# A change to a kernel

A Trainium2 kernel in Tile. Each change is traced through the code before it is run; then its result is given, and at the end why.

## The inputs

From the reference program:

~~~python
D_MODEL = 1024
BATCH = 1
SEQ = 1024
DEPTH = 2
HEAD_DIM = 64
N_A_LAYERS = DEPTH // 2
N_B_LAYERS = DEPTH - N_A_LAYERS
MAIN_W = (3 * D_MODEL) // 4
DIFF_HEADS = MAIN_W // (2 * HEAD_DIM)
DIFF_W = DIFF_HEADS * 2 * HEAD_DIM
SB_HEADS = MAIN_W // HEAD_DIM
SB_W = SB_HEADS * HEAD_DIM
MEM_HEADS = 4
MEM_LEN = 256
MEM_W = D_MODEL - MAIN_W
MEM_HEAD_DIM = MEM_W // MEM_HEADS
MIX_W = DIFF_W + MEM_W
A_IN = 3 * DIFF_W + MEM_W + MIX_W
B_IN = SB_W + MEM_W + MIX_W
ROPE_DIM = HEAD_DIM // 4
ROPE_THETA = 500000.0
BLOCK = 128
EPS = 1e-6
kernel_name = "yoco_diffattn_stickbreak_memory_hybrid"
_drawn_inputs = setup_inputs
def setup_inputs(seed: int = 0) -> dict:
    key = jax.random.key(seed)
    ks = jax.random.split(key, 24)
    nrm = lambda k, shape: jax.random.normal(k, shape, jnp.float32)
    gain = lambda k, shape: 1.0 + 0.02 * nrm(k, shape)
    s_in = D_MODEL ** -0.5
    return {
        "x": nrm(ks[0], (BATCH, SEQ, D_MODEL)),
        "mem": nrm(ks[1], (BATCH, MEM_LEN, D_MODEL)),
        "positions": jnp.broadcast_to(jnp.arange(SEQ, dtype=jnp.int32), (BATCH, SEQ)),
        "a_norm": gain(ks[2], (N_A_LAYERS, D_MODEL)),
        "a_w_in": nrm(ks[3], (N_A_LAYERS, D_MODEL, A_IN)) * s_in,
        "a_q_norm": gain(ks[4], (N_A_LAYERS, HEAD_DIM)),
        "a_k_norm": gain(ks[5], (N_A_LAYERS, HEAD_DIM)),
        "a_lambda_q1": 0.1 * nrm(ks[6], (N_A_LAYERS, HEAD_DIM)),
        "a_lambda_k1": 0.1 * nrm(ks[7], (N_A_LAYERS, HEAD_DIM)),
        "a_lambda_q2": 0.1 * nrm(ks[8], (N_A_LAYERS, HEAD_DIM)),
        "a_lambda_k2": 0.1 * nrm(ks[9], (N_A_LAYERS, HEAD_DIM)),
        "a_subln": gain(ks[10], (N_A_LAYERS, 2 * HEAD_DIM)),
        "a_w_out": nrm(ks[11], (N_A_LAYERS, MIX_W, D_MODEL)) * (MIX_W ** -0.5),
        "kv_norm": gain(ks[12], (D_MODEL,)),
        "w_kv_shared": nrm(ks[13], (D_MODEL, 2 * SB_W)) * s_in,
        "b_norm": gain(ks[14], (N_B_LAYERS, D_MODEL)),
        "b_w_in": nrm(ks[15], (N_B_LAYERS, D_MODEL, B_IN)) * s_in,
        "b_w_out": nrm(ks[16], (N_B_LAYERS, MIX_W, D_MODEL)) * (MIX_W ** -0.5),
        "mem_norm": gain(ks[17], (DEPTH, D_MODEL)),
        "mem_w_kv": nrm(ks[18], (DEPTH, D_MODEL, 2 * MEM_W)) * s_in,
        "mem_q_norm": gain(ks[19], (DEPTH, MEM_HEAD_DIM)),
        "mem_k_norm": gain(ks[20], (DEPTH, MEM_HEAD_DIM)),
    }
def setup_inputs(seed=0):
    import zlib
    import numpy as np
    out = dict(_drawn_inputs(seed))
    spreads = {}
    factors = {'a_norm': 3.328,
     'a_q_norm': 7.348,
     'a_k_norm': 6.316,
     'a_lambda_q1': 5.236,
     'a_lambda_k2': 8.0,
     'a_subln': 6.139,
     'kv_norm': 8.0,
     'b_norm': 8.0,
     'mem_norm': 8.0,
     'mem_q_norm': 8.0,
     'mem_k_norm': 8.0}
    for name, (base, spread) in spreads.items():
        noise = np.random.default_rng([zlib.crc32(name.encode()), seed]).standard_normal(out[name].shape)
        drawn = base * np.exp(spread * noise) if base else spread * noise
        out[name] = __import__('jax').numpy.asarray(drawn.astype(out[name].dtype))
    for name, factor in factors.items():
        out[name] = (out[name] * factor).astype(out[name].dtype)
    return out
~~~

## The kernel

This version passes the check below. Parts that the changes do not touch are left out, as marked.

~~~python
from contextlib import ExitStack
import concourse.bass as bass
import concourse.tile as tile
from concourse import mybir
from concourse._compat import with_exitstack
from concourse.masks import make_identity
F32 = mybir.dt.float32
F32R = mybir.dt.float32r
BF16 = mybir.dt.bfloat16
AF = mybir.ActivationFunctionType
ALU = mybir.AluOpType
AX = mybir.AxisListType
PSUM = bass.MemoryType.PSUM
EPS = 1e-6
LAMBDA_INIT = 0.2
NEG = -1e30
HP = 150
NH = 6
TWO_PI = 6.283185307179586476925286766559
GA, GKV, GB, GM, GS = 0, 8, 16, 24, 40
def _parts(value, bits, n):
    import math
    out = []
    for _ in range(n):
        m, e = math.frexp(value)
        q = math.ldexp(math.floor(m * 2 ** bits), e - bits)
        out.append(q)
        value -= q
        if value <= 0.0:
            break
    return out
@with_exitstack
def trunk(ctx: ExitStack, tc: tile.TileContext, xT, memT, pos, gains, vecs, wA, wAm, wAg, wAo,
          wB, wBm, wBg, wBo, wM, invf, out):
    nc = tc.nc
    P = 128
    V, S, G, T = nc.vector, nc.scalar, nc.gpsimd, nc.tensor
    cst = ctx.enter_context(tc.tile_pool(name="cst", bufs=1))
    hp = ctx.enter_context(tc.tile_pool(name="hp", bufs=2))
    wp = ctx.enter_context(tc.tile_pool(name="wp", bufs=11))
    rawp = ctx.enter_context(tc.tile_pool(name="rawp", bufs=4))
    kp = ctx.enter_context(tc.tile_pool(name="kp", bufs=3))
    vp = ctx.enter_context(tc.tile_pool(name="vp", bufs=3))
    qp = ctx.enter_context(tc.tile_pool(name="qp", bufs=6))
    ep = ctx.enter_context(tc.tile_pool(name="ep", bufs=4))
    wtp = ctx.enter_context(tc.tile_pool(name="wtp", bufs=2))
    wk = ctx.enter_context(tc.tile_pool(name="wk", bufs=2))
    sm = ctx.enter_context(tc.tile_pool(name="sm", bufs=4))
    slp = ctx.enter_context(tc.tile_pool(name="slp", bufs=5))
    drp = ctx.enter_context(tc.tile_pool(name="drp", bufs=1, space=bass.MemoryType.DRAM))
    psc = ctx.enter_context(tc.tile_pool(name="psc", bufs=3, space=PSUM))
    ppj = ctx.enter_context(tc.tile_pool(name="ppj", bufs=2, space=PSUM))
    ptr = ctx.enter_context(tc.tile_pool(name="ptr", bufs=3, space=PSUM))
    y_dr = [drp.tile([2, 8, P, 512], F32, name=f"y_dr{l}") for l in range(2)]
    kv_dr = drp.tile([P, 2, 512], F32, name="kv_dr")
    x1_dr = drp.tile([2, P, 8, 512], F32, name="x1_dr")
    identF = cst.tile([P, P], F32, name="identF")
    make_identity(nc, identF)
    identR = cst.tile([P, P], F32R, name="identR")
    V.tensor_copy(identR, identF)
    maskA = cst.tile([P, 512], BF16, name="maskA")
    V.memset(maskA, 0.0)
    G.affine_select(out=maskA[:, 384:], in_=maskA[:, 384:], pattern=[[-1, P]], compare_op=ALU.is_ge, fill=NEG,
                    base=0, channel_multiplier=1)
    onesD = cst.tile([P, 1], F32, name="onesD")
    V.memset(onesD, 1.0 / 1024.0)
    onesV = cst.tile([P, 1], F32, name="onesV")
    V.memset(onesV, 1.0 / 128.0)
    mhalf = cst.tile([P, 8], F32, name="mhalf")
    V.memset(mhalf, -0.5)
    gn = cst.tile([P, 41], F32, name="gn")
    nc.scalar.dma_start(gn, gains)
    vb = cst.tile([P, 6, 64], F32, name="vb")
    nc.scalar.dma_start(vb, vecs[0:6].partition_broadcast(P))
    V.tensor_scalar(vb[:, 0:6:2, :], vb[:, 0:6:2, :], 0.125, None, ALU.mult)
    pos_i = cst.tile([P, 8], mybir.dt.int32, name="pos_i")
    nc.scalar.dma_start(pos_i, pos)
    def tt(eng, out_, a, b, op):
        eng.tensor_tensor(out_, a, b, op)
    def urgent(off=HP):
        return tc.high_priority(offset=off)
    def rsqrt_pool(t, n):
        with urgent():
            G.tensor_tensor(t, t, mhalf[:, :n], ALU.pow)
    def load_w(src, n, gcols=(), way="pool"):
        raw = rawp.tile([P, 384], F32, name="raw", tag="raw")
        nc.sync.dma_start(raw[:, :n], src)
        w = wp.tile([P, 2, 384], F32R, name="w", tag="w")
        if way == "vector" and gcols:
            for a, b, g in gcols:
                S.activation(w[:, 0, a:b], raw[:, a:b], AF.Copy, scale=g)
                V.scalar_tensor_tensor(w[:, 1, a:b], raw[:, a:b], g, w[:, 0, a:b].bitcast(F32),
                                       ALU.mult, ALU.subtract)
# ... lines 94 to 101 left out
        return w
    def load_packed(src, gbase=None, way="pool"):
        ws = []
        flat = src.rearrange("p k m -> p (k m)")
        for i, k0 in enumerate((0, 3, 6)):
            n = min(3, 8 - k0)
            gc = ()
            if gbase is not None:
                gc = [(j * P, (j + 1) * P, gn[:, gbase + k0 + j:gbase + k0 + j + 1]) for j in range(n)]
            ws.append(load_w(flat[:, k0 * P:(k0 + n) * P], n * P, gc, way))
        return lambda part, kt: ws[kt // 3][:, part, (kt % 3) * P:(kt % 3 + 1) * P]
    r_t = [cst.tile([P, 8], F32, name=f"r_t{l}") for l in range(2)]
    er_t = [cst.tile([P, 8], F32, name=f"er_t{l}") for l in range(2)]
    rb = cst.tile([P, 1024], F32, name="rb")
    def squares(a, x, first):
        if first:
            S.activation(a[:, 0, :], x, AF.Square)
        else:
            S.activation(a[:, 1, :], x, AF.Square)
            tt(V, a[:, 0, :], a[:, 0, :], a[:, 1, :], ALU.add)
    def load_x(src, c, gbase, l, hs, pool, m, st=None):
        st = {} if st is None else st
        def piece(i):
            if i == 0:
                hs[c] = hp.tile([P, 2, 8, 512], F32R, name="h", tag="h")
                if l == 0:
                    st["a"] = ep.tile([P, 2, 512], F32, name="accs", tag="e")
            h = hs[c]
            xs = pool.tile([P, m, 512], F32, name="xs", tag="wT" if pool is wtp else "e")
            nc.sync.dma_start(xs, src[:, m * i:m * i + m, :])
            for j in range(m):
                kt = m * i + j
                if l == 0:
                    squares(st["a"], xs[:, j, :], kt == 0)
                if gbase is None:
                    S.copy(h[:, 0, kt, :], xs[:, j, :])
                    tt(V, h[:, 1, kt, :], xs[:, j, :], h[:, 0, kt, :].bitcast(F32), ALU.subtract)
                else:
                    g = gn[:, gbase + kt:gbase + kt + 1]
                    S.activation(h[:, 0, kt, :], xs[:, j, :], AF.Copy, scale=g)
                    V.scalar_tensor_tensor(h[:, 1, kt, :], xs[:, j, :], g, h[:, 0, kt, :].bitcast(F32),
                                           ALU.mult, ALU.subtract)
        r = r_t[l][:, 4 * c:4 * c + 4]
        def norms():
            ms = ptr.tile([P, 512], F32, name="ms", tag="tr")
            for b in range(4):
                T.matmul(ms[:, b:b + 1], st["a"][:, 0, b * P:(b + 1) * P], onesD, start=True, stop=True)
            V.tensor_scalar(r, ms[:, :4], EPS, None, ALU.add)
            V.tensor_scalar(er_t[l][:, 4 * c:4 * c + 4], r, EPS, None, ALU.mult)
            rsqrt_pool(r, 4)
        def rows():
            t = ptr.tile([P, 512], F32, name="rows", tag="tr")
            for b in range(4):
                T.matmul(t[:, b * P:(b + 1) * P], r[:, b:b + 1].broadcast_to([P, P]), identF,
                         start=True, stop=True)
            S.copy(rb[:, c * 512:(c + 1) * 512], t)
        return [(0, lambda i=i: piece(i)) for i in range(8 // m)], [(40, norms), (880, rows)]
    rope = cst.tile([P, 2, 8, 2, 16], F32, name="rope", tag="tab")
    cg, sg = rope[:, 0], rope[:, 1]
    keep = {}
    def stick_mask():
        m = keep["m"] = cst.tile([P, 1024], BF16, name="stick", tag="tab")
        V.memset(m, 0.0)
        G.affine_select(out=m[:, 896:], in_=m[:, 896:], pattern=[[-1, P]], compare_op=ALU.is_gt, fill=1.0,
                        base=0, channel_multiplier=1)
    def rope_tables():
        tab = ep.tile([P, 12, 64], F32, name="tab", tag="e")
# ... lines 169 to 174 left out
        MAGIC = 12582912.0
        big = TWO_PI * 4096.0
        V.tensor_scalar(m, ang, 1.0 / big, MAGIC, ALU.mult, ALU.add)
        V.tensor_scalar(m, m, MAGIC, None, ALU.subtract)
        for c in _parts(big, 7, 8):
            V.scalar_tensor_tensor(ang, m, -c, ang, ALU.mult, ALU.add)
        V.tensor_scalar(n, ang, 1.0 / TWO_PI, MAGIC, ALU.mult, ALU.add)
        V.tensor_scalar(n, n, MAGIC, None, ALU.subtract)
        for c in _parts(TWO_PI, 11, 4):
            V.scalar_tensor_tensor(ang, n, -c, ang, ALU.mult, ALU.add)
        pi = 3.1415925
        V.tensor_scalar(ang, ang, pi, -pi, ALU.min, ALU.max)
        S.activation(ra, ang, AF.Abs)
        hpi = tab[:, 8, :1]
        V.memset(hpi, TWO_PI / 4.0)
        S.activation(sn, ang, AF.Sin)
        S.activation(cs, ra, AF.Sin, scale=-1.0, bias=hpi)
        sn3 = sn.rearrange("p (b f) -> p b f", f=8)
        cs3 = cs.rearrange("p (b f) -> p b f", f=8)
        nsn = tab[:, 9, :]
        V.tensor_scalar(nsn, sn, -1.0, None, ALU.mult)
        nsn3 = nsn.rearrange("p (b f) -> p b f", f=8)
        for qk in range(2):
            gv = vb[:, qk, :]
            for half in range(2):
                sl = slice(half * 8, half * 8 + 8)
                so = slice(8 - half * 8, 16 - half * 8)
                tt(V, cg[:, :, qk, sl], cs3, gv[:, sl].unsqueeze(1).broadcast_to([P, 8, 8]), ALU.mult)
                tt(V, sg[:, :, qk, sl], nsn3 if half == 0 else sn3,
                   gv[:, so].unsqueeze(1).broadcast_to([P, 8, 8]), ALU.mult)
    nlam = cst.tile([P, 1], F32, name="nlam")
    def lambdas():
        lv = ep.tile([P, 6, 64], F32, name="lv", tag="e")
        nc.scalar.dma_start(lv[:, 0:4, :], vecs[6:10].partition_broadcast(P))
        t = lv[:, 4:6, :]
        d = sm.tile([P, 2], F32, name="ld", tag="ld", bufs=1)
        for i in range(2):
            tt(V, t[:, i, :], lv[:, 2 * i, :], lv[:, 2 * i + 1, :], ALU.mult)
        V.tensor_reduce(d, t, AX.X, ALU.add)
        S.activation(d, d, AF.Exp)
        tt(V, nlam, d[:, 1:2], d[:, 0:1], ALU.subtract)
        V.tensor_scalar(nlam, nlam, LAMBDA_INIT, None, ALU.subtract)
    def new_nat():
        return wk.tile([P, 10, 64], F32R, name="nat", tag="nat", bufs=3)
    def head_rs(ps, ng, er):
        sq = wk.tile([P, 256], F32, name="sq", tag="sq")
        S.activation(sq[:, :ng * 64], ps[:, :ng * 64], AF.Square, scale=0.125)
        ss = sm.tile([P, 4], F32, name="ss", tag="ss")
        V.tensor_reduce(ss[:, :ng], sq[:, :ng * 64].rearrange("p (g d) -> p g d", d=64), AX.X, ALU.add)
        V.tensor_scalar(ss[:, :ng], ss[:, :ng], er, None, ALU.add)
        rsqrt_pool(ss[:, :ng], ng)
        return ss
    def split_qk(A4, scale=None):
        nat = new_nat()
        kd = A4[:, 1, :, :].unsqueeze(2).broadcast_to([P, 2, 2, 64])
        kh = nat[:, 4:8, :].rearrange("p (c e) d -> p c e d", c=2)
        if scale is None:
            S.copy(nat[:, 0:4:3, :], A4[:, 0, :, :])
            S.copy(kh, kd)
        else:
            S.activation(nat[:, 0:4:3, :], A4[:, 0, :, :], AF.Copy, scale=scale)
            S.activation(kh, kd, AF.Copy, scale=scale)
        for i, (lo, hi) in enumerate(((1, 0), (8, 4))):
            o, a, h = nat[:, lo:lo + 2, :], A4[:, i, :, :], nat[:, hi:hi + 4:3, :].bitcast(F32)
            if scale is None:
                tt(G, o, a, h, ALU.subtract)
            else:
                V.scalar_tensor_tensor(o, a, scale, h, ALU.mult, ALU.subtract)
        return nat
    C512, C384, C256 = 648, 489, 327
    def mixed(main, fill):
        r = []
        tm, tf = sum(c for c, _ in main) or 1, sum(c for c, _ in fill) or 1
        i = j = 0
        dm = df = 0.0
        while i < len(main) or j < len(fill):
            if j >= len(fill) or (i < len(main) and dm / tm <= df / tf):
                r.append(main[i])
                i, dm = i + 1, dm + main[i][0]
            else:
                r.append(fill[j])
                j, df = j + 1, df + fill[j][0]
        return r
    def merge(main, fill):
        for _, f in mixed(main, fill):
            f()
    def mm3(o, a, b, first, last):
        T.matmul(o, a[0], b[0], start=first, stop=False)
        T.matmul(o, a[0], b[1], start=False, stop=False)
        T.matmul(o, a[1], b[0], start=False, stop=last)
    def P_chunks(u, b, hs):
        st = {}
        def go(kt):
            if kt == 0:
                st["ps"] = ppj.tile([P, 512], F32, name="pq", tag="pj")
            h, tok, w = hs[b // 4], slice((b % 4) * P, (b % 4 + 1) * P), u.ws[kt]
            mm3(st["ps"][:, :u.n], (h[:, 0, kt, tok], h[:, 1, kt, tok]), (w[:, 0, :u.n], w[:, 1, :u.n]),
                kt == 0, kt == 7)
            if kt == 7:
                u.evac(b, st["ps"])
        c = C384 if u.n == 384 else C256
        return [(c, lambda kt=kt: go(kt)) for kt in range(8)]
    def first_P(u, hs):
        st = []
        def go(kt):
            if kt == 0:
                st.extend(psc.tile([P, 512], F32, name="pq0", tag="sc") for _ in range(3))
                st.append(ptr.tile([P, 512], F32, name="pq0", tag="tr"))
            for b in range(4):
                h, tok, w = hs[0], slice(b * P, (b + 1) * P), u.ws[kt]
                mm3(st[b][:, :u.n], (h[:, 0, kt, tok], h[:, 1, kt, tok]), (w[:, 0, :u.n], w[:, 1, :u.n]),
                    kt == 0, kt == 7)
        def ev(b):
            u.evac(b, st[b])
        return [(4 * C384, lambda kt=kt: go(kt)) for kt in range(8)], [(0, lambda b=b: ev(b)) for b in range(4)]
    silu = {}
    def gate_chunks(l, t, wf, hs, c):
        st = {}
        def go(kt):
            if kt == 0:
                st["ps"] = ppj.tile([P, 512], F32, name="pg", tag="pj")
            f, h, ps = wf[t], hs[c], st["ps"]
            mm3(ps, (f(0, kt), f(1, kt)), (h[:, 0, kt, :], h[:, 1, kt, :]), kt == 0, kt == 7)
            if kt < 7:
                return
            tok = slice(c * 512, c * 512 + 512)
            sl = silu[(l, t, c)] = slp.tile([P, 512], F32, name="sl", tag="sl")
            if l == 0:
                tt(V, sl, ps, rb[:, tok], ALU.mult)
                S.activation(ps, sl, AF.Abs)
                S.activation(ps, ps, AF.Tanh, scale=0.5)
                for o in (0, 256):
                    e = wk.tile([P, 256], F32, name="ge", tag="tmp")
                    G.tensor_scalar(e, sl[:, o:o + 256], 0.0, None, ALU.min)
                    S.activation(e, e, AF.Exp)
                    V.scalar_tensor_tensor(e, ps[:, o:o + 256], 1.0, e, ALU.add, ALU.mult)
                    V.scalar_tensor_tensor(sl[:, o:o + 256], e, 0.5, sl[:, o:o + 256], ALU.mult, ALU.mult)
            else:
                tt(V, sl, ps, rb[:, tok], ALU.mult)
                S.activation(ps, sl, AF.Sigmoid)
                tt(V, sl, sl, ps, ALU.mult)
        return [(C512, lambda kt=kt: go(kt)) for kt in range(8)]
    def silu_cols(l, t, c):
        return silu[(l, t, c // 2)][:, c % 2 * 256:c % 2 * 256 + 256]
    def T_chunks(u, b):
        def keys():
            nat = u.nat[b]
            t = ptr.tile([P, 512], F32, name="ta", tag="tr")
            for i in range(3):
                T.transpose(t.bitcast(F32R)[:, i * P:(i + 1) * P], nat[:, 4 + 2 * i:6 + 2 * i, :], identR)
            o = (b % 4) * P
            with urgent():
                S.copy(u.k[b // 4][:, :, o:o + P], t[:, :384].rearrange("p (g t) -> p g t", g=3))
        def queries():
            nat = u.nat.pop(b)
            t = ptr.tile([P, 512], F32, name="tb", tag="tr")
            for i in range(2):
                T.transpose(t.bitcast(F32R)[:, i * P:(i + 1) * P], nat[:, 2 * i:2 * i + 2, :], identR)
            q = qp.tile([P, 2, P], F32R, name="q", tag="q")
            with urgent():
                S.copy(q, t[:, :256].rearrange("p (g t) -> p g t", g=2))
            u.q[b] = q
        return [(400, keys), (400, queries)]
    def pieces_of(b):
        L = (b + 1) * P
        return [(o, min(512, L - o)) for o in range(0, L, 512)]
    def scores(u, c, b, i):
        o, n = pieces_of(b)[i]
        rows = slice(64 * c, 64 * c + 64)
        q, k = u.q[b], u.k[i]
        sc = psc.tile([P, 512], F32, name="sc", tag="sc")
        m = max(n, 256)
        T.matmul(sc[:, :m], q[:, c, :], k[:, c, :m], start=True, stop=False)
        T.matmul(sc[:, :m], q[rows, c, :], k[rows, 2, :m], start=False, stop=True)
        return sc[:, :n]
    def scores_cost(n):
        return 2 * 0.4245 * max(n, 256) + 30
    def to_wT(w, nk, wT, qo, k0=0):
        t = ptr.tile([P, 512], F32, name="tw", tag="tr")
        for j in range(nk):
            T.transpose(t[:, j * P:(j + 1) * P], w[:, j * P:(j + 1) * P], identF)
        t3 = t[:, :nk * P].rearrange("p (k q) -> p k q", k=nk)
        hi = wT[:, 0, k0:k0 + nk, qo:qo + P]
        with urgent():
            S.copy(hi, t3)
            tt(V, wT[:, 1, k0:k0 + nk, qo:qo + P], t3, hi.bitcast(F32), ALU.subtract)
    def new_wT(n):
        return [wtp.tile([P, 2, 4, 256], F32R, name="wT", tag="wT") for _ in range(n)]
    def causal_wT(u, b, key):
        cc = b // 2
        ng = (2 * cc + 2 + 3) // 4
        def go(g):
            if b % 2 == 0 and g == 0:
                u.wT = new_wT(ng)
                k = 2 * cc + 1
                G.memset(u.wT[k // 4][:, :, k % 4, 0:P].bitcast(F32), 0.0)
            n = min(4, b + 1 - 4 * g)
            to_wT(u.w[key][:, g * 512:g * 512 + n * P], n, u.wT[g], (b % 2) * P)
            if g == (b + 4) // 4 - 1:
                u.w.pop(key)
        return [(109 * min(4, b + 1 - 4 * g), lambda g=g: go(g)) for g in range((b + 4) // 4)]
    def store_y(l, t, c, y):
        nc.sync.dma_start(y_dr[l][c // 2, t, :, (c % 2) * 256:(c % 2) * 256 + 256], y)
    splits = {}
    def y_split(l, c):
        if (l, c) not in splits:
            splits[(l, c)] = hp.tile([P, 2, 8, 512], F32R, name="yh", tag="h")
        return splits[(l, c)]
    def halves(l, t, c, P0, P1):
        tmp = wk.tile([P, 256], F32, name="tmp", tag="tmp")
        y = wk.tile([P, 256], F32, name="y", tag="y")
        S.copy(tmp[0:64, :], P0[64:128, :])
        S.copy(tmp[64:128, :], P1[0:64, :])
        tt(V, y[0:64, :], P0[0:64, :], tmp[0:64, :], ALU.add)
        tt(V, y[64:128, :], P1[64:128, :], tmp[64:128, :], ALU.add)
        tt(G, y, y, silu_cols(l, t, c), ALU.mult)
        yh = y_split(l, c // 2)
        o = slice(c % 2 * 256, c % 2 * 256 + 256)
        S.copy(yh[:, 0, t, o], y)
        tt(G, yh[:, 1, t, o], y, yh[:, 0, t, o].bitcast(F32), ALU.subtract)
    rmem = cst.tile([P, 2], F32, name="rmem")
    ermem = cst.tile([P, 2], F32, name="ermem")
    class MemUnit:
        n = 256
        def __init__(self, l):
            self.l = l
            self.nat, self.q, self.w = {}, {}, {}
        def kv_products(self, banks):
            l = self.l
            st = {}
            def go(kt):
                if kt == 0:
                    pool, tag = banks
                    st["ps"] = [pool.tile([P, 512], F32, name="pm", tag=tag) for _ in range(2)]
                    if l == 0:
                        st["acc"] = wk.tile([P, 256], F32, name="accm", tag="y")
                x = rawp.tile([P, 384], F32, name="raw", tag="raw")[:, :256]
                nc.sync.dma_start(x, memT[:, kt, :])
                g = gn[:, GM + 8 * l + kt:GM + 8 * l + kt + 1]
                hm = wp.tile([P, 2, 384], F32R, name="hm", tag="w")
                S.activation(hm[:, 0, :256], x, AF.Copy, scale=g)
                V.scalar_tensor_tensor(hm[:, 1, :256], x, g, hm[:, 0, :256].bitcast(F32),
                                       ALU.mult, ALU.subtract)
                if l == 0:
                    acc = st["acc"]
                    S.activation(acc if kt == 0 else x, x, AF.Square)
                    if kt:
                        tt(V, acc, acc, x, ALU.add)
                ws = [load_w(wM[l, :, kt, 256 * i:256 * i + 256], 256, way="vector") for i in range(2)]
                for mb in range(2):
                    tok = slice(mb * P, mb * P + P)
                    for i in range(2):
                        mm3(st["ps"][mb][:, 256 * i:256 * i + 256], (hm[:, 0, tok], hm[:, 1, tok]),
                            (ws[i][:, 0, :256], ws[i][:, 1, :256]),
                            kt == 0 and i == 0, kt == 7 and i == 1)
            def take():
                if l == 0:
                    ms = ptr.tile([P, 512], F32, name="ms", tag="tr")
                    for b in range(2):
                        T.matmul(ms[:, b:b + 1], st["acc"][:, b * P:(b + 1) * P], onesD, start=True, stop=True)
                    V.tensor_scalar(rmem, ms[:, :2], EPS, None, ALU.add)
                    V.tensor_scalar(ermem, rmem, EPS, None, ALU.mult)
                    rsqrt_pool(rmem, 2)
                self.kv = []
                for mb in range(2):
                    raw = slp.tile([P, 512], F32, name="kvp", tag="sl")
# ... lines 441 to 445 left out
        def kv_chunks(self):
            l = self.l
            st = {}
            def stats():
                self.km = kp.tile([P, 6, 256], F32R, name="km", tag="k")
                self.vm = vp.tile([P, 2, 4, 2, 64], F32R, name="vm", tag="v")
                st["nat"] = []
                for mb in range(2):
                    ps = self.kv[mb]
                    if l == 1:
                        ps = slp.tile([P, 512], F32, name="kvm", tag="sl")
# ... lines 457 to 462 left out
                    v3 = ps[:, 256:512].rearrange("p (g d) -> p g d", d=64)
                    S.activation(self.vm[:, mb, :, 0, :], v3, AF.Copy, scale=r)
                    V.scalar_tensor_tensor(self.vm[:, mb, :, 1, :], v3, r, self.vm[:, mb, :, 0, :].bitcast(F32),
                                           ALU.mult, ALU.subtract)
                    st["nat"].append(A3)
            def prep(mb, i):
                A3 = st["nat"][mb][:, 2 * i:2 * i + 2, :]
                nat = st["t", mb, i] = new_nat()
                S.copy(nat[:, 0:4, :].rearrange("p (h e) d -> p h e d", e=2),
                       A3.unsqueeze(2).broadcast_to([P, 2, 2, 64]))
                tt(V, nat[:, 4:6, :], A3, nat[:, 0:4:2, :].bitcast(F32), ALU.subtract)
            def turn(mb, i):
                nat = st["t", mb, i]
                ta = ptr.tile([P, 512], F32, name="ta", tag="tr")
                for h in range(3):
                    T.transpose(ta.bitcast(F32R)[:, h * P:(h + 1) * P], nat[:, 2 * h:2 * h + 2, :], identR)
                m = slice(mb * P, mb * P + P)
                S.copy(self.km[:, 2 * i:2 * i + 2, m], ta[:, :256].rearrange("p (g t) -> p g t", g=2))
                S.copy(self.km[:, 4 + i, m], ta[:, 256:384])
# ... lines 482 to 484 left out
        def evac(self, b, ps):
            l = self.l
            rs = head_rs(ps, 4, er_t[l][:, b:b + 1])
            A = wk.tile([P, 256], F32, name="A", tag="A")
# ... lines 489 to 499 left out
        def T(self, b):
            def go():
                nat = self.nat.pop(b)
                ta = ptr.tile([P, 512], F32, name="ta", tag="tr")
                for h in range(4):
                    T.transpose(ta.bitcast(F32R)[:, h * P:(h + 1) * P], nat[:, 2 * h:2 * h + 2, :], identR)
                q = [qp.tile([P, 2, P], F32R, name="q", tag="q") for _ in range(2)]
                for i in range(2):
                    S.copy(q[i], ta[:, 256 * i:256 * i + 256].rearrange("p (g t) -> p g t", g=2))
                self.q[b] = q
            return [(224, go)]
        def S(self, b):
            st = {}
            def go(i):
                if i == 0:
                    st["e"] = ep.tile([P, 1032], F32, name="e", tag="e")
                    st["l"] = sm.tile([P, 4], F32, name="ls", tag="ls")
                sc = psc.tile([P, 512], F32, name="sc", tag="sc")
                q, km = self.q[b], self.km
                rows = slice(64 * i, 64 * i + 64)
                for j in range(2):
                    o = sc[:, j * 256:(j + 1) * 256]
                    T.matmul(o, q[j][:, i, :], km[:, 2 * j + i, :], start=True, stop=False)
                    T.matmul(o, q[j][rows, i, :], km[rows, 4 + j, :], start=False, stop=True)
                nm = sm.tile([P, 2], F32, name="nm", tag="nm")
                V.tensor_reduce(nm, sc.rearrange("p (h m) -> p h m", h=2), AX.X, ALU.max, negate=True)
                e, ls = st["e"][:, 512 * i:512 * i + 512], st["l"][:, 2 * i:2 * i + 2]
                for j in range(2):
                    sl = slice(j * 256, (j + 1) * 256)
                    S.activation(e[:, sl], sc[:, sl], AF.Exp, bias=nm[:, j:j + 1], accum_out=ls[:, j:j + 1])
                V.reciprocal(ls, ls)
                for j in range(2):
                    sl = slice(j * 256, (j + 1) * 256)
                    with urgent():
                        G.tensor_scalar(e[:, sl], e[:, sl], ls[:, j:j + 1], 0.0, ALU.mult, ALU.add)
                if i == 1:
                    self.q.pop(b)
                    self.w[b] = st["e"]
            return [(440, lambda i=i: go(i)) for i in range(2)]
        def W(self, b):
            def go(i):
                if b % 2 == 0 and i == 0:
                    self.wT = new_wT(2)
                to_wT(self.w[b][:, i * 512:(i + 1) * 512], 4, self.wT[i], (b % 2) * P)
                if i == 1:
                    self.w.pop(b)
            def av(i):
                t = ptr.tile([P, 512], F32, name="av", tag="tr")
                for h in range(2):
                    o = t[:, h * 256:(h + 1) * 256]
                    for kb in range(2):
                        st = self.vm[:, kb, 2 * i + h, :, :]
                        wt = self.wT[h][:, :, 2 * i + kb, :]
                        T.matmul(o, st, wt[:, 0, :], start=(kb == 0), stop=False)
                        T.matmul(o, st, wt[:, 1, :], start=False, stop=(kb == 1))
                halves(self.l, 6 + i, b // 2, t[:, 0:256], t[:, 256:512])
            r = [(436, lambda i=i: go(i)) for i in range(2)]
            return r, ([(872, lambda i=i: av(i)) for i in range(2)] if b % 2 else []), []
    class DiffUnit:
        n = 384
        def __init__(self, h):
            self.h = h
            self.k, self.v, self.nat, self.q, self.w, self.l2 = [], [], {}, {}, {}, {}
        def evac(self, b, ps):
            if b % 4 == 0:
                self.k.append(kp.tile([P, 3, 512], F32R, name="k", tag="k"))
                self.v.append(vp.tile([P, 4, 2, P], F32R, name="v", tag="v"))
            r = r_t[0][:, b:b + 1]
            rs = head_rs(ps, 4, er_t[0][:, b:b + 1])
            A = wk.tile([P, 256], F32, name="A", tag="A")
            B = wk.tile([P, 64], F32, name="B", tag="B", bufs=1)
# ... lines 571 to 582 left out
            v = self.v[b // 4][:, b % 4, :, :]
            S.activation(v[:, 0, :], ps[:, 256:384], AF.Copy, scale=r)
            V.scalar_tensor_tensor(v[:, 1, :], ps[:, 256:384], r, v[:, 0, :].bitcast(F32),
                                   ALU.mult, ALU.subtract)
# ... lines 587 to 589 left out
        def T(self, b):
            return T_chunks(self, b)
        def S(self, b):
            L = (b + 1) * P
# ... lines 594 to 596 left out
            def go(c, i):
                if c == 0 and i == 0:
                    if b % 2 == 0:
                        self.l2[b // 2] = sm.tile([P, 2], F32, name="l2", tag="l2")
                    st["l"] = sm.tile([P, 2, 2], F32, name="lsd", tag="ls")
                if i == 0:
                    st["m"] = sm.tile([P, 2], F32, name="nmd", tag="nm")
                    st["sc"] = []
                sc = scores(self, c, b, i)
                st["sc"].append(sc)
                nm, n = st["m"], ps[i][1]
                if i < len(ps) - 1:
                    V.reduce_max(nm[:, 1:2], sc, AX.X)
                    return
                V.tensor_tensor_reduce(sc, sc, maskA[:, 512 - n:], 1.0, NEG, ALU.add, ALU.max, nm[:, 0:1])
                V.tensor_scalar(nm[:, 0:1], nm[:, 0:1], nm[:, 1:2] if two else -1.0, -1.0 if two else None,
                                ALU.max if two else ALU.mult, ALU.mult if two else ALU.bypass)
                e = ep.tile([P, 1032], F32, name="e", tag="e")
                st["e"].append(e)
                for j, (o, n) in enumerate(ps):
                    S.activation(e[:, o:o + n], st["sc"][j], AF.Exp, bias=nm[:, 0:1],
                                 accum_out=st["l"][:, j, c:c + 1])
                if c == 0:
# ... lines 620 to 624 left out
                rat = sm.tile([P, 1], F32, name="rat", tag="rat")
# ... lines 626 to 632 left out
        def W(self, b):
# ... lines 634 to 638 left out
            def av(k0, k1):
                if k0 == 0:
                    st["av"] = ptr.tile([P, 512], F32, name="av", tag="tr")
# ... lines 642 to 650 left out
                sq = wk.tile([P, 256], F32, name="sqo", tag="sq")
                S.activation(sq, o, AF.Square)
                og = wk.tile([P, 256], F32, name="og", tag="tmp")
                V.scalar_tensor_tensor(og, o, gn[:, GS:GS + 1], silu_cols(0, self.h, c), ALU.mult, ALU.mult)
                st["sq"], st["og"] = sq, og
            def fin1():
                sp = ptr.tile([P, 512], F32, name="st", tag="tr")
                for j in range(2):
                    T.matmul(sp[:, j:j + 1], st["sq"][:, j * P:(j + 1) * P], onesV, start=True, stop=True)
                rr = sm.tile([P, 2], F32, name="rr", tag="rr")
                tt(V, rr, sp[:, :2], self.l2.pop(c), ALU.add)
                rsqrt_pool(rr, 2)
                st["rr"] = rr
            def fin2():
                bc = ptr.tile([P, 512], F32, name="bc", tag="tr")
                for j in range(2):
                    T.matmul(bc[:, j * P:(j + 1) * P], st["rr"][:, j:j + 1].broadcast_to([P, P]), identF,
                             start=True, stop=True)
                y = wk.tile([P, 256], F32, name="y", tag="y")
                V.scalar_tensor_tensor(y, st["og"], 1.0 - LAMBDA_INIT, bc[:, :256], ALU.mult, ALU.mult)
                store_y(0, self.h, c, y)
            return (r, [(654, lambda k=k: av(k, k + 2)) for k in range(0, b + 1, 2)], [(20, fin1), (440, fin2)])
    class StickUnit:
        n = 384
        def __init__(self, h):
            self.h = h
            self.k, self.v, self.nat, self.q, self.w = [], [], {}, {}, {}
        def evac(self, b, ps):
            if b % 4 == 0:
                self.k.append(kp.tile([P, 3, 512], F32R, name="k", tag="k"))
                self.v.append(vp.tile([P, 4, 4, 64], F32R, name="v", tag="v"))
            r = r_t[1][:, b:b + 1]
            self.nat[b] = split_qk(ps[:, :256].rearrange("p (a c d) -> p a c d", a=2, c=2), r)
            v = self.v[b // 4][:, b % 4, :, :]
            pv = ps[:, 256:384].rearrange("p (c d) -> p c d", c=2)
            S.activation(v[:, 0:4:3, :], pv, AF.Copy, scale=r)
            V.scalar_tensor_tensor(v[:, 1:3, :], pv, r, v[:, 0:4:3, :].bitcast(F32), ALU.mult, ALU.subtract)
        def T(self, b):
            return T_chunks(self, b)
        def S(self, bc):
            b, c = bc
            L = (b + 1) * P
            ps = pieces_of(b)
            st = {}
            def go(i):
                if i == 0:
                    st["b"] = ep.tile([P, 1032], F32, name="be", tag="e")
                    st["u"] = ep.tile([P, 1032], F32, name="u", tag="e")
                be, u = st["b"], st["u"]
                o, n = ps[i]
                sc = scores(self, c, b, i)
                S.activation(u[:, o:o + n], sc, AF.Sigmoid, scale=-0.125)
                S.activation(be[:, o:o + n], sc, AF.Sigmoid, scale=0.125)
                if i < len(ps) - 1:
                    return
# ... lines 706 to 716 left out
        def W(self, bc):
# ... lines 718 to 722 left out
            def av(k0, k1):
                if c == 0 and k0 == 0:
                    self.avt = wk.tile([P, 256], F32, name="avt", tag="tmp")
                if k0 == 0:
                    self.avp = ptr.tile([P, 512], F32, name="av", tag="tr")
# ... lines 728 to 735 left out
                if c == 0:
                    self.y = wk.tile([P, 256], F32, name="y", tag="y")
                tmp = self.avt
                lo, hi = (slice(0, 64), slice(64, 128))
                d, s_ = (lo, hi) if c == 0 else (hi, lo)
                S.copy(tmp[d, :], o[s_, :])
                tt(V, self.y[d, :], o[d, :], tmp[d, :], ALU.add)
                if c == 1:
                    tt(G, self.y, self.y, silu_cols(1, self.h, cc), ALU.mult)
                    store_y(1, self.h, cc, self.y)
            return r, [(436, lambda k=k: av(k, k + 2)) for k in range(0, b + 1, 2)], []
    def out_proj(l, c, wo):
        st = {}
        x1_st[c] = st
        def load(t):
            yh = y_split(l, c)
            ys = vp.tile([P, 2, 512], F32, name="ys", tag="v")
            nc.sync.dma_start(ys, y_dr[l][c, t:t + 2].rearrange("t p n -> p t n"))
            S.copy(yh[:, 0, t:t + 2, :], ys)
            tt(V, yh[:, 1, t:t + 2, :], ys, yh[:, 0, t:t + 2, :].bitcast(F32), ALU.subtract)
        def go(m, i):
            if i == 0:
                st["f", m] = load_packed(wo[m], way="vector")
                st["ps", m] = ppj.tile([P, 512], F32, name="po", tag="pj")
                if m % 2 == 0:
                    st["res"] = vp.tile([P, 2, 512], F32, name="res", tag="v")
# ... lines 762 to 764 left out
            if i == 7:
                res = st["res"][:, m % 2, :]
                tt(V, res, ps, res, ALU.add)
                if l == 0:
                    if m == 0:
                        st["a"] = kp.tile([P, 2, 512], F32, name="accs", tag="k")
# ... lines 771 to 777 left out
    def spread(a, b):
        return [x for i in range(len(a)) for x in [a[i]] + b[i * len(b) // len(a):(i + 1) * len(b) // len(a)]]
    def plan(l, mem, hs):
        wq, wg, wm = (wA, wAg, wAm) if l == 0 else (wB, wBg, wBm)
        gl = None if l == 0 else GB
        gm = () if l == 0 else [(0, 256, GB)]
        gh = () if l == 0 else [(0, 128, GB), (128, 384, GKV)]
        U = DiffUnit if l == 0 else StickUnit
        groups = [U(h) for h in range(NH)] + [mem]
        wf, fills, ts, ss = {}, {}, {}, {}
        def add(d, n, items):
            d.setdefault(n, []).extend(items)
        def load_gate(t):
            return [(0, lambda: wf.__setitem__(t, load_packed(wg[t], gl)))]
        def load_u(u, ways=("pool",) * 8):
            u.ws = [None] * 8
            src, n, gb = (wm, 256, gm) if u is mem else (wq[u.h], 384, gh)
            def go(kt):
                gc = [(a, b, gn[:, g + kt:g + kt + 1]) for a, b, g in gb]
                u.ws[kt] = load_w(src[:, kt, :], n, gc, ways[kt])
            return [(0, lambda kt=kt: go(kt)) for kt in range(8)]
        def gates(t):
            return gate_chunks(l, t, wf, hs, 0) + gate_chunks(l, t, wf, hs, 1)
        for g, u in enumerate(groups):
            t = 6 if u is mem else u.h
            for b in range(8):
                n = 8 * g + b
                s = n - 3
                early = l == 0 and n < 4
                if g == 0:
                    if b == 0:
                        if l == 0:
                            a, e = first_P(u, hs)
                            s0, s1 = start0(u, wq[0], a, load_gate(0))
                            gs = gates(0)
                            add(fills, 0, s0 + e + gs[:8])
                            add(fills, 1, gs[8:13] + s1 + gs[13:])
                        else:
                            first[l] = load_u(u, ("vector", "vector", "vector", "pool") * 2)
                            add(fills, s, load_gate(0))
                    if l == 1 and b == 3:
                        add(fills, s, gates(0))
                elif b == 0:
                    gs = gates(t)
                    if u is mem:
                        a, (p, e) = mem.kv_chunks()
                        turned = p[:2] + e[:1] + p[2:3] + e[1:2] + p[3:] + e[2:]
                        if l == 0:
                            kv = mem.kv_products((ppj, "pj"))
                            add(fills, s, kv[:4] + spread(kv[4:], load_u(u)))
                            add(fills, s + 1, a + load_gate(6) + gs[:8] + turned + gs[8:])
                        else:
                            add(fills, s - 1, a)
                            add(fills, s, spread(spread(gs, turned), load_u(u)))
                    else:
                        add(fills, s, spread(gs, load_u(u)))
                elif b == 4 and u is mem:
                    add(fills, s, load_gate(7) + gates(7))
                if not early:
                    add(fills, s, P_chunks(u, b, hs))
                if b == 5 and g + 1 < len(groups) - (l == 0):
                    add(fills, s, load_gate(6 if groups[g + 1] is mem else groups[g + 1].h))
                add(ts, 1 + n // 2 if early else n - 1, u.T(b))
                if isinstance(u, StickUnit):
                    if b % 2:
                        add(ss, n, [(u, (b - 1, 0)), (u, (b, 0))])
                        add(ss, n + 1, [(u, (b - 1, 1)), (u, (b, 1))])
                else:
                    add(ss, 2 + n // 2 if early else n, [(u, b)])
        return fills, ts, ss
    def start0(u, wq, products, more):
        pieces, stats = load_x(xT[0], 0, GA, 0, hs0, ep, 2)
        pieces1, stats1 = load_x(xT[1], 1, GA, 0, hs0, wtp, 4)
        u.ws = []
        def w(kt):
            u.ws.append(load_w(wq[:, kt, :], 384))
        r = [(0, rope_tables)]
        for kt in range(8):
            if kt % 2 == 0:
                r.append(pieces[kt // 2])
            r.append((0, lambda kt=kt: w(kt)))
            r.append(products[kt])
        return r + more + pieces1 + stats + [(0, lambdas)], stats1
    first = {}
    def run_layer(l, mem, planned, early, tail):
        fills, ts, ss = planned
        fins = []
        lag = 2 - l
        for n in range(min(fills), max(ss) + lag + 2):
            main = list(early.get(n, []))
            ws, avs = [], []
            nf = []
            for u, a in ss.get(n - lag, []):
                r, av, fin = u.W(a)
                ws.append(r)
                avs.append(av)
                nf += fin
            sc = [u.S(a) for u, a in ss.get(n, [])]
            T_ = ts.get(n, [])
            flat = lambda x: [z for y in x for z in y]
            if l == 0:
                sc = flat(sc)
                main += flat(ws) + fins[:1] + T_ + sc[:2] + flat(avs) + sc[2:] + fins[1:]
            else:
                order = (ws[:1] + [T_] + sc[:1] + ws[1:2] + sc[1:2] + avs + sc[2:] + ws[2:])
                main += flat(order)
            fins = nf
            merge(main, fills.get(n, []) + tail.get(n, []))
        for _, f in fins:
            f()
    x1_st = {}
    hs0, hs1 = [None, None], [None, None]
    mems = [MemUnit(0), MemUnit(1)]
    NS = 8 * (NH + 1)
    def ends(l, wo):
        load0, go0 = out_proj(l, 0, wo)
        load1, go1 = out_proj(l, 1, wo)
        tail = {NS - 5: load0, NS - 3: go0[0:6] + go0[8:14], NS - 2: go0[6:8] + go0[14:24],
                NS - 1: go0[24:36], NS: load1 + go0[36:48], NS + 1: go0[48:56]}
        return tail, go0[56:], go1
    tail, go0, go1 = ends(0, wAo)
    run_layer(0, mems[0], plan(0, mems[0], hs0), {}, tail)
    planned = plan(1, mems[1], hs1)
    kv = mems[1].kv_products((psc, "sc"))
    p0, s0 = load_x(x1_dr[0], 0, None, 1, hs1, ep, 2, x1_st[0])
    p1, s1 = load_x(x1_dr[1], 1, None, 1, hs1, ep, 2, x1_st[1])
    rest = p0 + go1[:24] + s0[:1] + go1[24:32] + s0[1:] + go1[32:57] + first[1] + go1[57:]
    merge(kv, go0 + rest[:-8])
    merge([], rest[-8:])
    merge([], p1)
    stick_mask()
    tail, go0, go1 = ends(1, wBo)
    run_layer(1, mems[1], planned, {-1: s1[:1], 0: s1[1:]}, tail)
    merge([], go0 + go1)
def _layout(inputs):
    import numpy as np
    f = {k: np.asarray(v) for k, v in inputs.items()}
    c = np.ascontiguousarray
    def kt(w):
        return w.reshape(8, 128, -1).transpose(1, 0, 2)
    def mt(w):
        return c(w.reshape(8, 128, 8, 128).transpose(2, 1, 0, 3))
    a = {}
    x = f["x"][0]
    a["xT"] = c(x.reshape(2, 512, 8, 128).transpose(0, 3, 2, 1))
    a["memT"] = c(kt(f["mem"][0].T))
    a["pos"] = c(f["positions"][0].reshape(8, 128).T)
    cols = [f["a_norm"][0], f["kv_norm"], f["b_norm"][0], f["mem_norm"][0], f["mem_norm"][1]]
    a["gains"] = c(np.concatenate([v.reshape(8, 128).T for v in cols] + [f["a_subln"][0][:, None]], axis=1))
    a["vecs"] = c(np.stack([f["a_q_norm"][0], f["a_k_norm"][0], f["mem_q_norm"][0], f["mem_k_norm"][0],
                            f["mem_q_norm"][1], f["mem_k_norm"][1], f["a_lambda_q1"][0],
                            f["a_lambda_k1"][0], f["a_lambda_q2"][0], f["a_lambda_k2"][0]]))
    w = f["a_w_in"][0]
    heads = []
    for h in range(6):
        s = [w[:, o + k * 384 + h * 64:o + k * 384 + h * 64 + 64] for o in (0, 768) for k in (0, 1)]
        heads.append(kt(np.concatenate(s + [w[:, 1536 + h * 128:1536 + h * 128 + 128]], axis=1)))
    a["wA"] = c(np.stack(heads))
    a["wAm"] = c(kt(w[:, 2304:2560]))
    a["wAg"] = mt(w[:, 2560:3584])
    a["wAo"] = mt(f["a_w_out"][0])
    w, s = f["b_w_in"][0], f["w_kv_shared"]
    heads = []
    for h in range(6):
        o = slice(h * 128, h * 128 + 128)
        heads.append(kt(np.concatenate([w[:, :768][:, o], s[:, :768][:, o], s[:, 768:][:, o]], axis=1)))
    a["wB"] = c(np.stack(heads))
    a["wBm"] = c(kt(w[:, 768:1024]))
    a["wBg"] = mt(w[:, 1024:2048])
    a["wBo"] = mt(f["b_w_out"][0])
    a["wM"] = c(np.stack([kt(f["mem_w_kv"][l]) for l in range(2)]))
    a["invf"] = (np.float32(500000.0) ** (-np.arange(0, 16, 2, dtype=np.float32) / np.float32(16))).astype(np.float32)
    return a
_INS = ["xT", "memT", "pos", "gains", "vecs", "wA", "wAm", "wAg", "wAo", "wB", "wBm", "wBg", "wBo", "wM", "invf"]
def kernel(**inputs):
    import numpy as _np
    import concourse.bacc as _bacc
    import concourse.tile as _tile
    from concourse import mybir as _mybir
    from concourse.bass_utils import run_bass_kernel_spmd as _run
    lay = _layout(inputs)
    nc = _bacc.Bacc("TRN2", target_bir_lowering=False, num_devices=1)
    arrays, args = {}, []
    for name in _INS:
        a = lay[name]
        arrays[f"in_{name}_dram"] = a
        args.append(nc.dram_tensor(f"in_{name}_dram", a.shape, _mybir.dt.from_np(a.dtype), kind="ExternalInput").ap())
    args.append(nc.dram_tensor("out_0_dram", (2, 8, 128, 512), _mybir.dt.from_np(_np.dtype("float32")), kind="ExternalOutput").ap())
    with _tile.TileContext(nc, schedule_with_timeline_sim=True) as tc:
        with tc.manual_schedule(engines={_mybir.EngineType.PE}):
            trunk(tc, *args)
    r = _run(nc, [arrays], core_ids=[0])
    o = r.results[0]["out_0_dram"]
    return _np.ascontiguousarray(o.transpose(0, 3, 1, 2).reshape(1, 1024, 1024))
~~~

## The check

Each version is built for the chip and then run in the instruction-level simulator with its race detector on. The run must end, and the outputs must be finite and agree with the reference within bounds. A version can fail by a data race, a semaphore race, a deadlock, NaN or inf, wrong values, a read of memory that it has not written, or a refusal by the build. The simulator fills memory that was never written with NaN and refuses most reads of bytes that still belong to an earlier tile. Tile gives a tile its slot at its first write; tiles of one tag take their slots in the order in which the code first writes them, while other ready work may be reordered; a deadlock over slots is found when the kernel is built. The race detector takes semaphore waits and drains, with what follows from them, as order. Queue order serves between TensorE's matmuls and transposes, except in the row-tile case below; on another engine it does not order a compute instruction's write after an earlier compute instruction's read, whatever the distance. It also counts as data races, when nothing orders them, two engines on one PSUM bank and 32-partition quadrant, reads included; two matmuls from different row tiles of one tiling mode into one bank and quadrant; and two Pool instructions in which different Q7 cores both read or both write the same 16 partitions, the cores being counted from each operand's start partition. A wait on an engine's compute instruction covers its earlier compute instructions. Most reads of SBUF or PSUM bytes last written under another tensor's name are refused, padding included.

## Change 1, to the kernel above

~~~diff
--- before.py
+++ after.py
@@ -301,14 +301,16 @@
             sl = silu[(l, t, c)] = slp.tile([P, 512], F32, name="sl", tag="sl")
             if l == 0:
                 tt(V, sl, ps, rb[:, tok], ALU.mult)
-                S.activation(ps, sl, AF.Abs)
-                S.activation(ps, ps, AF.Tanh, scale=0.5)
                 for o in (0, 256):
+                    g = sl[:, o:o + 256]
+                    a = wk.tile([P, 256], F32, name="ga", tag="tmp")
                     e = wk.tile([P, 256], F32, name="ge", tag="tmp")
-                    G.tensor_scalar(e, sl[:, o:o + 256], 0.0, None, ALU.min)
+                    S.activation(a, g, AF.Abs)
+                    G.tensor_scalar(e, g, 0.0, None, ALU.min)
+                    S.activation(a, a, AF.Tanh, scale=0.5)
                     S.activation(e, e, AF.Exp)
-                    V.scalar_tensor_tensor(e, ps[:, o:o + 256], 1.0, e, ALU.add, ALU.mult)
-                    V.scalar_tensor_tensor(sl[:, o:o + 256], e, 0.5, sl[:, o:o + 256], ALU.mult, ALU.mult)
+                    V.scalar_tensor_tensor(e, a, 1.0, e, ALU.add, ALU.mult)
+                    V.scalar_tensor_tensor(g, e, 0.5, g, ALU.mult, ALU.mult)
             else:
                 tt(V, sl, ps, rb[:, tok], ALU.mult)
                 S.activation(ps, sl, AF.Sigmoid)
@@ -877,7 +879,8 @@
             flat = lambda x: [z for y in x for z in y]
             if l == 0:
                 sc = flat(sc)
-                main += flat(ws) + fins[:1] + T_ + sc[:2] + flat(avs) + sc[2:] + fins[1:]
+                ws, avs = flat(ws), flat(avs)
+                main += (fins[:1] + ws + sc[:2] + T_ + avs + fins[1:] + sc[2:]) if n > 3 else (fins[:1] + ws + T_ + sc[:2] + avs + fins[1:] + sc[2:])
             else:
                 order = (ws[:1] + [T_] + sc[:1] + ws[1:2] + sc[1:2] + avs + sc[2:] + ws[2:])
                 main += flat(order)
~~~

### Trace

1. The diff, hunk by hunk.
 - Hunk 1, `gate_chunks`, l == 0: Abs and Tanh no longer go into the PSUM tile `ps` (ppj, "pj"). They go into a new `a` of wk, tag "tmp", [128, 256] F32, twice per gate. `e` keeps tag "tmp", and `g` is a view of `sl`.
 - Hunk 2, `run_layer`, l == 0: for n > 3 the main list becomes `fins[:1] + ws + sc[:2] + T_ + avs + fins[1:] + sc[2:]`. For n <= 3 it is `fins[:1] + ws + T_ + sc[:2] + avs + fins[1:] + sc[2:]`. Touched: PE order of score matmuls, key/query transposes, av and fin, and the tiles q, k, "tr", "sc", "e", "tmp".

2. Hunk 1, operands. `S.activation(a, g, AF.Abs)` is SBUF to SBUF on ScalarE. `G.tensor_scalar(e, g, ...)` is SBUF only, so the GpSimd ban on PSUM is kept. `V.scalar_tensor_tensor(e, a, 1.0, e, ...)` reads a and e, both written in full (256 columns) just before. All start at partition 0, so there is no quadrant mismatch. Shapes agree.

3. Hunk 1, values. Original: (tanh(|x|/2)+1) * exp(min(x,0)) * 0.5 * x. New: the same expression on each half. `g` at o=0 covers columns 0:256 and at o=256 covers 256:512. The last V line overwrites `g` after a and e have been derived from it; Tile tracks those reads. The value is unchanged. `ps` is now read only by `tt(V, sl, ps, rb[:, tok], ALU.mult)`, so its bank is free sooner and fewer engines share it.

4. Hunk 1, slots. "tmp" has wk's 2 buffers. First writes per gate: a0, e0, a1, e1. a1 needs a0's release (the first V line) and e1 needs e0's (the second V line). Neither waits on a later tile, so a gate alone runs.
 Can `og` hold a slot across a gate? It is written in av's last part and released in fin2. At n=5, og of c=0 is live, a takes the other slot, and e waits for fin2. fin2 needs the PE to reach `bc`, past av of c=1. The "av" bank of c=1 may be held while og of c=1 waits, but "tr" has 3 banks. In the new order `fins[1:]` follows avs directly, and gate or product fill items use no "tr" bank. `y` has 2 slots of its own. The chain e -> og(0) -> bc closes without touching a or e. No cycle shows in the printed lines; lines 642-650 and evac's lines are left out and are not guessed at.

5. Hunk 2, iteration contents. For g=0, b=0..3 are early: `add(ts, 1 + n // 2 ...)` gives ts[1]={0,1} and ts[2]={2,3}, and ss[2]={0,1}, ss[3]={2,3}. From n=4 on, ts[n-1] holds T(b) and ss[n] holds S(b). So ts[3]={T(4)}, ts[4]={T(5)}, ss[4]={S(4)}, ts[5]={T(6)}, ss[5]={S(5)}.
 Queries: S(4) uses u.q[4], made by T(4) in iteration 3. The dictionary lookups therefore succeed with sc ahead of T_.

6. Do the scores read only keys written by then? `scores` has `m = max(n, 256)` and `T.matmul(sc[:, :m], q[:, c, :], k[:, c, :m], ...)`. With a piece of n=128 the matmul reads 256 key columns, that is, block b+1's columns too.
 b=4: `pieces_of(4)`: L=640, pieces (0,512) and (512,128). The second piece has n=128, m=256 and k = u.k[1], and reads columns 0:256 of groups c and 2.
 Writers of u.k[1]: `S.copy(u.k[b // 4][:, :, o:o + P], ...)` in `keys`, o=(b%4)*128. Block 4 writes 0:128 (iteration 3). Block 5 writes 128:256, from T(5) in ts[4].

7. Order at n=4. The old list put T_ before sc[:2], so keys(5) preceded the read. The new branch n > 3 applies at 4: sc[:2] then T_. For DiffUnit at b=4 the score items run over (c, i) by the body's `if c == 0 and i == 0` and `if i == 0: st["m"]`, with c outer. sc[:2] is (0,0),(0,1), and (0,1) is exactly the 128-column piece on u.k[1]. It is emitted before T(5).
 Could a fill item supply the columns? Fills hold evac through P_chunks. evac makes the tile object with `kp.tile` at b=4; its left-out lines are not shown writing k. The printed writer of k columns is `keys`, called from ts only. `merge` keeps main's own order, and the PE order is manual, so nothing puts the transpose of block 5 first. Tile sees the copy as a write after the read.

8. What is in those bytes? kp has 3 slots of tag "k". At n=4 only head 0's k[0] and k[1] have been first-written, so k[1] is in a fresh kp slot whose columns 128:256 have not been written. The matmul streams never-written bytes as its moving operand. The unwanted outputs at sc columns 128:256 are dropped by `return sc[:, :n]`, so the final numbers would not show it, but the read itself happens.

9. Other trips. n=8 (head 1, b=0): L=128, one piece, m=256; sc has two items, both ahead of T(1) in ts[8]; u.k[0] columns 128:256 are unwritten. n=12 repeats the b=4 case, and there the slots have been reused, so the bytes belong to an earlier head's tile. Middle trip n=5: b=5 has a second piece of 256, m=256, covered by keys(4) and keys(5); clean. b=2: n=384, m=384, clean. b=0 in head 0 falls at n=2, in the branch that keeps T_ first, and T(1) ran at n=1; clean. The n > 3 test protects the early start only.

10. Remaining order moves. fin1 ahead of ws: it reads st["sq"] and l2, set an iteration earlier. fin2 still follows avs, and rr comes from fin1. ws before avs is kept, so wT is written before use. Layer 1's order still has T_ before sc. Nothing further fails here.

11. Weighing. Hunk 1 holds; its riskiest point, two "tmp" slots with og live, closes through the free "tr" bank. Hunk 2 makes the 256-column minimum in `scores` read block b+1's keys before `keys` has written them, at n=4 on every schedule since the PE order is fixed. The forecast is a refused read of unwritten memory, ahead of any NaN or value comparison; NaN along the way is the weaker alternative.

Verdict before the run: it reads memory that it has not written, or goes out of bounds (chance of passing: 4 in 100).

### Result

The version read memory that it had not written, or went out of bounds.

~~~text
RuntimeError: Attempt to read data for sbuf tensor k_662 (id: 93) accessed memory that's partially uninitialized
~~~

## Trying a fix

Steps 6 to 8 found this. The k_662 tile fits u.k[1] at n=4, partially uninitialized in columns 128:256. Step 9's n=8 and n=12 share the slip: T_ must precede sc[:2] wherever n is a multiple of 4. Layer 1's order already does so.

~~~diff
--- before.py
+++ after.py
@@ -881,5 +881,5 @@
                 sc = flat(sc)
                 ws, avs = flat(ws), flat(avs)
-                main += (fins[:1] + ws + sc[:2] + T_ + avs + fins[1:] + sc[2:]) if n > 3 else (fins[:1] + ws + T_ + sc[:2] + avs + fins[1:] + sc[2:])
+                main += (fins[:1] + ws + sc[:2] + T_ + avs + fins[1:] + sc[2:]) if n > 3 and n % 4 else (fins[:1] + ws + T_ + sc[:2] + avs + fins[1:] + sc[2:])
             else:
                 order = (ws[:1] + [T_] + sc[:1] + ws[1:2] + sc[1:2] + avs + sc[2:] + ws[2:])
~~~

At n = 4, 8, 12 and so on, keys of block b+1 now precede the widened score matmul. Other `DiffUnit` trips with n > 3 have last pieces of 256 columns or more, within blocks already turned. No tile or space is added. The remaining risk is a slot deadlock: gates take two tmp tiles while og may hold one until fin2, which the fixed PE order should still reach. A pass is likelier than not. Chance of passing: 77 in 100.

The patched version passed the check.

The run confirms that the branch test was the fault and that there is no slot deadlock; the patched version was not run on a chip. The patch cures it, giving up the scores-first order on trips where `n % 4` is 0. "wherever n is a multiple of 4" is too wide: at n=48 and 52 `MemUnit.S` reads `km`, not the keys of block b+1, so `T_` need not lead there.

## Why change 1 failed

The rule comes from the check's description and the message: a matmul may read only bytes already written under that tile, and a column that is read and then dropped still counts as read. The width that decides is `m = max(n, 256)` in `scores`, not the 128 columns that are kept. Before the change `T_` stood before `sc[:2]` in the one list for every n, so the `keys` copy of block b+1 came first.

Only the checker objects. The Trainium skill's TensorE page has the moving operand stream column by column, so the stale columns reach only output columns 128:256, and `return sc[:, :n]` drops them.

The trace in hindsight. The forecast of the trace was right. Steps 6 and 7 decided it, with the 256-column minimum set against `ts[4]` coming after `sc[:2]`; step 8 gave the fresh slot. Step 7 infers the order of the score items from the body of `go`, since the list that `DiffUnit.S` returns is among the left-out lines 626 to 632.

Step 10 is false in "it reads st["sq"] and l2, set an iteration earlier". That holds for `sq`. The `l2` tile is created in S: for c=0 that is n=2, while fin1 runs at n=5, three iterations later; for c=2 it is n=4 against n=8.

Step 4 is too broad in "gate or product fill items use no "tr" bank". It holds for `gate_chunks` and `P_chunks`, which are the ones at n=5, but `first_P` and `take` in `kv_products` each take a `ptr` tile of tag "tr".

Recounted and holding: `ts[1]`={0,1}, L=640 with pieces 512 and 128, and the n=8 and n=12 repeats.

The patched version keeps the new `ga` tiles, the moved fins and, where n > 3 is not a multiple of 4, the scores ahead of `T_`. Its pass settles the "tmp" slot doubt of step 4 for the build and simulator. Step 4 leaned on left-out lines 642-650 and evac, and said so.

To carry over. When a change moves a read ahead of a write, such as score matmuls ahead of the key transposes, compute the columns actually read, including a minimum width such as `max(n, 256)`, and check for each block which iteration writes the padding columns, and whether that write stands before the read within it.
